# A change to a kernel

A Trainium2 kernel in raw Bass. Each change is traced through the code before it is run; then its result is given, and at the end why.

## The inputs

From the reference program:

~~~python
D_MODEL = 1024
BATCH = 1
SEQ = 512
DEPTH = 1
EPS = 1e-6
SSM_EXPAND = 2
D_INNER = SSM_EXPAND * D_MODEL
SSM_HEAD_DIM = 64
N_SSM_HEADS = D_INNER // SSM_HEAD_DIM
N_SSM_GROUPS = 4
D_STATE = 128
SSM_CONV = 4
SSM_CHUNK = 128
CONV_DIM = D_INNER + 2 * N_SSM_GROUPS * D_STATE
D_SC = D_MODEL
SC_CONV = 3
N_ATT_HEADS = 16
ATT_HEAD_DIM = 64
ATT_V_DIM = 64
Q_LORA = 384
KV_LORA = 256
N_IDX_HEADS = 8
D_IDX = 64
TOPK_MAX = 256
Q_BLOCK = 128
ATT_SCALE = ATT_HEAD_DIM ** -0.5
IDX_SCALE = (N_IDX_HEADS * D_IDX) ** -0.5
N_EXPERT_GROUPS = 4
EXPERTS_PER_GROUP = 4
N_EXPERTS = N_EXPERT_GROUPS * EXPERTS_PER_GROUP
D_EXPERT = 512
TOP_K_EXPERTS = 2
SPLIT_SIZES = (D_INNER, CONV_DIM, N_SSM_HEADS,
               D_SC, D_SC, D_SC,
               Q_LORA, KV_LORA, D_IDX, N_IDX_HEADS,
               D_MODEL, D_MODEL, D_MODEL)
SPLIT_POINTS = tuple(int(v) for v in np.cumsum(SPLIT_SIZES)[:-1])
N_IN = int(sum(SPLIT_SIZES))
F32 = jnp.float32
~~~

The reference program's inputs, by name, type and shape:

~~~text
x: float32 [1, 512, 1024]
norm1_g: float32 [1, 1024]
w_in: float32 [1, 1024, 12008]
ssm_conv_w: float32 [1, 4, 3072]
ssm_conv_b: float32 [1, 3072]
ssm_dt_bias: float32 [1, 32]
ssm_a_log: float32 [1, 32]
ssm_d: float32 [1, 32]
ssm_norm_g: float32 [1, 2048]
ssm_w_out: float32 [1, 2048, 1024]
sc_conv_w: float32 [1, 3, 1024]
sc_w_out: float32 [1, 1024, 1024]
att_q_norm_g: float32 [1, 384]
att_kv_norm_g: float32 [1, 256]
idx_k_norm_g: float32 [1, 64]
att_w_uq: float32 [1, 384, 16, 64]
idx_w_q: float32 [1, 384, 8, 64]
att_w_uk: float32 [1, 16, 64, 256]
att_w_uv: float32 [1, 16, 256, 64]
att_w_out: float32 [1, 1024, 1024]
mix_w_out: float32 [1, 1024, 1024]
norm2_g: float32 [1, 1024]
moe_w_group: float32 [1, 1024, 4]
moe_b_group: float32 [1, 4]
moe_w_expert: float32 [1, 1024, 16]
moe_b_expert: float32 [1, 16]
moe_w_gate: float32 [1, 16, 1024, 512]
moe_w_up: float32 [1, 16, 1024, 512]
moe_w_down: float32 [1, 16, 512, 1024]
final_norm_g: float32 [1024]
~~~

## The kernel

This version passes the check below. Parts that the changes do not touch are left out, as marked.

~~~python
from contextlib import ExitStack
import numpy as np
# ... lines 3 to 8 stand in the diff
P = 128
D = 1024
S = 512
KT = D // P
TT = S // P
EPS = 1e-6
D_INNER = 2048
# ... lines 16 to 22 left out
QT = Q_LORA // P
KV_LORA = 256
RT = KV_LORA // P
D_IDX = 64
# ... lines 27 to 33 left out
UNSEEN = -1e38
TAKEN = -3e38
EXPERTS = 16
# ... lines 37 to 42 stand in the diff
C_SC = C_KG + 1
C_CONV = C_SC + KT * SC_TAPS
C_NG = C_CONV + GROUPS * 6 * (TAPS + 1)
C_G2 = C_NG + D_INNER // P
NCOL = C_G2 + KT
# ... lines 48 to 52 left out
NROW = R_RB + EG + EXPERTS
class Marks:
    def __init__(self, eng, sem):
        self.eng, self.sem, self.n, self.base = eng, sem, 0, 0
    def mark(self, ins):
        ins.then_inc(self.sem, 1)
        self.n += 1
    def settle(self):
        self.eng.wait_ge(self.sem, self.base + self.n)
    def loop(self, i, per):
        self.before, self.per = self.n, per
        self.base, self.n = i * per + self.n, 0
    def end(self, reps):
        assert self.n == self.per, (self.n, self.per)
        self.base, self.n = 0, self.before + reps * self.per
def build(nc, t, debug=None):
    with ExitStack() as ctx:
        def sb(name, shape):
            return ctx.enter_context(nc.sbuf_tensor(name, shape, F32))
        sems = {}
        def sem(name):
            if name not in sems:
                sems[name] = ctx.enter_context(nc.semaphore(name))
            return sems[name]
        hT = sb("hT", [P, KT, S])
        gatedT = sb("gatedT", [P, KT, S])
        oT = sb("oT", [P, KT, S])
        WA = sb("WA", [P, 4096])
        WB = sb("WB", [P, 4096])
        WC = sb("WC", [P, 4096])
        WD = sb("WD", [P, 4096])
        arena = sb("arena", [P, 21504])
        cols = sb("cols", [P, NCOL])
        rows = sb("rows", [P, NROW])
        ident = sb("ident", [P, P])
        tri_le = sb("tri_le", [P, P])
        tri_gt = sb("tri_gt", [P, P])
        ones = sb("ones", [P, P])
        small = sb("small", [P, 256])
        dt_sb = sb("dt_sb", [P, TT, SSM_HEADS])
# ... lines 93 to 98 stand in the diff
            if len(shape) == 2:
                ap = ap.rearrange("p (a b) -> p a b", a=shape[0])
            if len(shape) == 3:
                ap = ap.rearrange("p (a b c) -> p a b c", a=shape[0], b=shape[1])
            return ap, at + n
        cqT, at = part(0, QT, S)
        kvn, at = part(at, TT, KV_LORA)
        kvnT, at = part(at, RT, S)
        kidxT, at = part(at, S)
        bias, at_att = part(at, P * (1 + 2 + 3 + 4))
        BIAS_AT = [0, P, 3 * P, 6 * P]
        x_sb, at = part(at_att, TT, D)
        kvraw, at = part(at, TT, KVC)
        qraw, at = part(at, TT, Q_LORA)
        kdup, at = part(at, TT, 2 * D_IDX)
        qiT, at = part(at, 4, S)
        relu, at = part(at, 2, S)
        sc_u, at = part(at, S + SC_TAPS - 1)
        sc_v, at = part(at, S)
        sc_w, at = part(at, S)
        assert at <= 21504
        qlatT, at = part(at_att, HQ * RT, S)
        probs, at = part(at, 4, S)
        PT, at = part(at, 2, TT, HQ * P)
# ... lines 123 to 128 left out
        ynT, at_local = part(0, D_INNER // P, S)
        xsT, at = part(at_local, 6, S)
        conv, at = part(at, 2, S)
        xdt, at = part(at, TT, S)
        xend, at = part(at, 2, S)
        y, at = part(at, TT, S)
        decay, at = part(at, 2, 4, P)
        da_tri, at = part(at, 2, 4, P)
        mix_m, at = part(at, 4, 4, P)
# ... lines 138 to 146 left out
        mergedT, at = part(at_local, KT, S)
        sig, at = part(at, 3, S)
        branch, at = part(at, 2, S)
        x2, at_moe = part(at, TT, D)
        w_merge = WA[:].rearrange("p (k n) -> p k n", k=32)
        w_gates = WB[:, 0:3072].rearrange("p (k j n) -> p k j n", k=KT, j=3)
# ... lines 153 to 170 stand in the diff
        wa_kv = WA[:, 0:KT * KVC].rearrange("p (k n) -> p k n", k=KT)
        wb_q = WB[:, 0:KT * Q_LORA].rearrange("p (k n) -> p k n", k=KT)
        wc_dt = WC[:, 0:KT * SSM_HEADS].rearrange("p (k n) -> p k n", k=KT)
        wd_idx = WD[:, 0:QT * 512].rearrange("p (k n) -> p k n", k=QT)
        w_sc = [w[:, 0:KT * 3 * P].rearrange("p (k j n) -> p k j n", k=KT, j=3) for w in (WA, WB)]
        ms = small[:, 0:4]
        rstd = small[:, 4:8]
        ms2 = small[:, 8:20]
        rstd2 = small[:, 20:32]
        m8 = small[:, 32:40]
        widx = small[:, 40:72].rearrange("p (t h) -> p t h", t=TT)
        powm = small[:, 72:84]
# ... lines 183 to 186 left out
        m16 = small[:, 100:104]
        r16 = small[:, 104:108]
# ... lines 189 to 191 left out
        def _(sp):
            sp.dma_start(x_sb, t["x"].rearrange("t p d -> p t d")).then_inc(sem("x_loaded"), 16)
            sp.dma_start(cols[:], t["cols"]).then_inc(sem("params_loaded"), 16)
            sp.dma_start(rows[:], t["rows"].broadcast_to([P, NROW])).then_inc(sem("params_loaded"), 16)
# ... lines 196 to 217 left out
            def load_group(g, first=False):
                if not first:
                    sp.wait_ge(sem("conv_in"), g * 6 - 2)
                sp.dma_start(WA[:], t["w_ssm_x"][g]).then_inc(sem("w_ssm_x_loaded"), 16)
                if not first:
                    sp.wait_ge(sem("conv_in"), g * 6)
                sp.dma_start(WB[:, 0:2048], t["w_ssm_bc"][g]).then_inc(sem("w_ssm_bc_loaded"), 16)
# ... lines 225 to 228 left out
                sp.dma_start(WC[:], t["w_z"][g]).then_inc(sem("w_z_loaded"), 16)
# ... lines 230 to 234 left out
            sp.dma_start(WA[:], t["w_merge"][0]).then_inc(sem("w_merge_loaded"), 16)
            sp.dma_start(WB[:, 0:3072], t["w_gates"][0]).then_inc(sem("w_gates_loaded"), 16)
            sp.wait_ge(sem("pair_done"), 12 * GROUPS - 8)
# ... lines 238 to 264 stand in the diff
            sp.wait_ge(sem("out_stored"), 16 * TT)
            if debug:
                debug(sp, sem, dict(oT=oT, ynT=ynT, x2=x2, hT=hT, cqT=cqT, kvn=kvn, kvnT=kvnT, kidxT=kidxT, bias=bias, gatedT=gatedT, dt_sb=dt_sb, ex_sb=ex_sb))
        @block.gpsimd
        def _(pool):
            def tri(ap, op, base, mult, step):
# ... lines 271 to 276 stand in the diff
            tri(ident[:], ALU.is_equal, 0, 1, -1)
            tri(tri_le[:], ALU.is_ge, 0, -1, 1)
            tri(tri_gt[:], ALU.is_gt, 0, 1, -1)
            pool.memset(bias[:, 0:P], 0.0).then_inc(sem("bias_zero"), 1)
            pool.wait_ge(sem("bias_zero"), 1)
            pool.affine_select(out=bias[:, 0:P], in_=bias[:, 0:P], compare_op=ALU.is_ge, fill=-BIG, base=0,
# ... lines 283 to 290 stand in the diff
                pool.affine_select(out=dg, in_=dg, compare_op=ALU.is_ge, fill=UNSEEN, base=0,
                                   pattern=[[-1, P]], channel_multiplier=1).then_inc(sem("score_hidden"), 1)
            own = Marks(pool, sem("pool_sc"))
            for u in range(2):
                pool.sem_inc(sem(f"sc_gated{u}"), 1)
            with pool.Fori(0, KT // 2) as i:
                own.loop(i, 2 * 7)
                for u in range(2):
# ... lines 299 to 314 left out
                    pool.tensor_copy(gatedT[:, 2 * i + u, :], sc_w).then_inc(sem(f"sc_gated{u}"), 1)
                own.end(KT // 2)
            with pool.Fori(0, GROUPS) as g:
# ... lines 318 to 324 left out
                for c in range(TT):
                    if c < TT - 1:
# ... lines 327 to 329 left out
                        ex = ex_sb[:, 1, c, bass.ds(g * GH, GH)].unsqueeze(2).to_broadcast([P, GH, HEAD])
                        pool.tensor_tensor(heads(xend[:, c % 2]), heads(xdt[:, c]), ex, ALU.mult).then_inc(sem("xend_ready"), 1)
                        triangle(2 * c + 2)
# ... lines 333 to 342 stand in the diff
            for k in range(KT):
                if k == 0:
# ... lines 345 to 348 left out
            for n, (w, cn, ready) in enumerate((
                    (wa_kv, KVC, "w_kv_loaded"), (wb_q, Q_LORA, "w_q_loaded"), (wc_dt, SSM_HEADS, "w_dt_loaded"))):
                pe.wait_ge(sem(ready), 16)
# ... lines 352 to 363 left out
            for j in range(QT + RT + 1):
# ... lines 365 to 367 left out
                for c in range(TT):
                    src = (qraw[:, c, j * P:(j + 1) * P] if j < QT else
# ... lines 370 to 386 left out
            for b in range(1, TT):
                for h in range(IDX_HEADS):
                    if n >= 2:
                        pe.wait_ge(sem("dots_taken"), n - 1)
                    half = slice(64 * (h % 2), 64 * (h % 2) + 64)
# ... lines 392 to 405 left out
            with pe.Fori(0, TT) as hg:
# ... lines 407 to 409 left out
                def half(h):
# ... lines 411 to 470 left out
                        pe.wait_ge(sem("y_taken"), g * 4 + j + 1)
# ... lines 472 to 531 left out
            pe.wait_ge(sem("y_taken"), 4 * GROUPS + 4)
            for u in range(2):
                pe.wait_ge(sem(f"sc_gated{u}"), KT // 2 + 1)
            with pe.Fori(0, KT) as n:
# ... lines 536 to 542 left out
                for j in range(3):
# ... lines 544 to 546 left out
                    ins.then_inc(sem("gate_done"), 1)
            pe.wait_ge(sem("w_mix_loaded"), 32)
            pe.wait_ge(sem("merged"), KT + 1)
            for b in range(8):
                c, half = b // 2, b % 2
# ... lines 552 to 554 left out
            pe.wait_ge(sem("h2_ready"), TT)
# ... lines 556 to 560 left out
            pe.wait_ge(sem("w_router_loaded"), 16)
            for c in range(TT):
                for k in range(KT):
# ... lines 564 to 588 stand in the diff
            for k in range(KT):
                act.wait_ge(sem("x_turned"), k + 1)
                act.activation(hT[:, k, :], psum[k][:], ACT.Copy, scale=cols[:, C_G1 + k:C_G1 + k + 1]).then_inc(sem("hT_ready"), 1)
            for c in range(TT):
                act.wait_ge(sem("kq_projected"), c + 1)
                act.activation(kvraw[:, c, :], psum[c][:, 0:KVC], ACT.Copy).then_inc(sem("kv_taken"), 1)
            for c in range(TT):
                act.wait_ge(sem("kq_projected"), TT + c + 1)
                act.activation(qraw[:, c, :], psum[4 + c][:, 0:Q_LORA], ACT.Copy).then_inc(sem("q_taken"), 1)
            act.wait_ge(sem("dtabs_ready"), 1)
            act.activation(da_sb[:], da_sb[:], ACT.Exp, scale=-1.0).then_inc(sem("dtexp_ready"), 1)
            act.activation(rows[:, R_ALOG:R_ALOG + SSM_HEADS], rows[:, R_ALOG:R_ALOG + SSM_HEADS], ACT.Exp).then_inc(sem("dtexp_ready"), 1)
            for j in range(QT + RT + 1):
                act.wait_ge(sem("latents_turned"), j + 1)
                src = psum[4 + j % 4][:]
# ... lines 604 to 668 left out
            act.sem_inc(sem("y_taken"), 4)
# ... lines 670 to 673 left out
            with act.Fori(0, GROUPS) as g:
                for j in range(6):
                    act.wait_ge(sem("conv_out"), g * 6 + j + 1)
                    act.activation(xsT[:, j, :], conv[:, j % 2], ACT.Silu,
                                   bias=cols[:, bass.ds(C_CONV + TAPS + g * 30 + j * 5, 1)]).then_inc(sem("conv_ready"), 1)
                for c in range(TT):
                    act.wait_ge(sem("pair_done"), g * 12 + c + 1)
                    act.activation(sz[:, c, :], psum[6 + c % 2][:], ACT.Silu).then_inc(sem("pair_taken"), 1)
                act.wait_ge(sem("b_turned"), g + 1)
                act.activation(b_tok, psum[4][:], ACT.Copy).then_inc(sem("btok_ready"), 1)
# ... lines 684 to 687 left out
                for j in range(4):
                    act.wait_ge(sem("y_turned"), g * 4 + j + 1)
                    act.activation(ynT[:, bass.ds(g * 4 + j, 1), :].rearrange("p o s -> p (o s)"), psum[j][:], ACT.Copy,
                                   scale=cols[:, bass.ds(C_NG + g * 4 + j, 1)]).then_inc(sem("y_taken"), 1)
            act.sem_inc(sem("gate_taken"), 3)
            with act.Fori(0, KT) as n:
                for j in range(3):
                    act.wait_ge(sem("gate_done"), n * 3 + j + 1)
                    act.wait_ge(sem("branch_taken"), n * 3 + j + 1)
                    act.activation(sig[:, j, :], psum[3 + j][:], ACT.Sigmoid).then_inc(sem("gate_taken"), 1)
            for k in range(KT):
                act.wait_ge(sem("h2_turned"), k + 1)
                act.activation(h2T[:, k, :], psum[k][:], ACT.Copy, scale=cols[:, C_G2 + k:C_G2 + k + 1]).then_inc(sem("h2T_ready"), 1)
            act.wait_ge(sem("rt_in"), 1)
# ... lines 702 to 715 stand in the diff
                own.settle()
            dve.tensor_scalar(ms, ms, 1.0 / D, EPS, ALU.mult, ALU.add).then_inc(sem("ms_ready"), 1)
            dve.wait_ge(sem("rstd_ready"), 1)
            for c in range(TT):
                dve.tensor_scalar(x_sb[:, c, :], x_sb[:, c, :], rstd[:, c:c + 1], None, ALU.mult).then_inc(sem("xn_ready"), 1)
# ... lines 721 to 729 left out
            for c in range(TT):
                own.mark(dve.tensor_tensor_reduce(sq[:, 0:Q_LORA], qraw[:, c, :], qraw[:, c, :], 1.0, 0.0, ALU.mult, ALU.add, ms2[:, c:c + 1]))
# ... lines 732 to 738 stand in the diff
                dve.wait_ge(sem("kq_projected"), 2 * TT + c + 1)
                own.mark(dve.tensor_tensor(dt_sb[:, c, :], psum[c][:, 0:SSM_HEADS], dtb, ALU.add))
            own.settle()
# ... lines 742 to 748 stand in the diff
                                                  in1=rows[:, R_KVG:R_KVG + KV_LORA], op0=ALU.mult, op1=ALU.mult))
                for u in range(2):
                    own.mark(dve.tensor_scalar(kdup[:, c, u * D_IDX:(u + 1) * D_IDX], kvraw[:, c, KV_LORA:KV_LORA + D_IDX],
                                               rstd2[:, 8 + c:9 + c], None, ALU.mult))
            own.settle()
            dve.tensor_scalar(widx, kvraw[:, :, KV_LORA + D_IDX:KVC], IDX_SCALE, None, ALU.mult).then_inc(sem("latents_scaled"), 3)
# ... lines 755 to 807 left out
            with dve.Fori(0, TT) as hg:
                def largest(s):
# ... lines 810 to 813 left out
                    dve.tensor_tensor_reduce(probs[:, s % 4, 0:n], psum[2 + s % 2][:, 0:n], bias[:, BIAS_AT[b]:BIAS_AT[b] + n],
                                             1.0, TAKEN, ALU.add, ALU.max, pmax[:, s % 4:s % 4 + 1]).then_inc(sem("logits_taken"), 1)
                    dve.wait_ge(sem("logits_taken"), hg * 16 + s + 1 + 2)
                    dve.tensor_scalar(nmax[:, s % 4:s % 4 + 1], pmax[:, s % 4:s % 4 + 1], -ATT_SCALE, None, ALU.mult).then_inc(sem("max_ready"), 1)
                def divide(s):
                    n = (s // HQ + 1) * P
                    dve.wait_ge(sem("exp_done"), hg * 16 + s + 1)
                    dve.reciprocal(pinv[:, s % 4:s % 4 + 1], psums[:, s % 4:s % 4 + 1]).then_inc(sem("pinv_ready"), 1)
                    dve.wait_ge(sem("pinv_ready"), hg * 16 + s + 1)
                    pr = probs[:, s % 4, 0:n]
                    dve.tensor_scalar(pr, pr, pinv[:, s % 4:s % 4 + 1], None, ALU.mult).then_inc(sem("probs_ready"), 1)
                def take_olat(b):
                    for r in range(RT):
                        dve.wait_ge(sem("olat_done"), hg * 8 + 2 * b + r + 1)
# ... lines 828 to 835 left out
                take_olat(TT - 1)
            dve.wait_ge(sem("head_done"), 14 * TT)
# ... lines 838 to 844 stand in the diff
                    w = [cols[:, bass.ds(C_CONV + k + g * 30 + j * 5, 1)] for k in range(TAPS)]
                    a, src = conv[:, j % 2], psum[j][:]
# ... lines 847 to 867 left out
                for c in range(TT):
# ... lines 869 to 872 left out
                    if c < TT - 1:
# ... lines 874 to 876 left out
                        else:
# ... lines 878 to 881 left out
                            dve.tensor_tensor(state, state, psum[5][:], ALU.add).then_inc(sem("state_ready"), 1)
# ... lines 883 to 896 left out
                dve.tensor_scalar(m16, m16, 1.0 / 512, EPS, ALU.mult, ALU.add).then_inc(sem("yms_ready"), 1)
                dve.wait_ge(sem("yrstd_ready"), g + 1)
                for c in range(TT):
                    dve.tensor_scalar(y[:, c], y[:, c], r16[:, c:c + 1], None, ALU.mult).then_inc(sem("yn_ready"), 1)
                own.end(GROUPS)
# ... lines 902 to 908 stand in the diff
                for j in range(3):
                    dve.wait_ge(sem("branch_done"), n * 3 + j + 1)
# ... lines 911 to 913 left out
                    if j == 1:
                        own.mark(dve.tensor_tensor(branch[:, 0], branch[:, 0], branch[:, 1], ALU.add))
                        own.settle()
                    if j == 2:
# ... lines 918 to 925 stand in the diff
                a = x2[:, c, half * 512:(half + 1) * 512]
                own.mark(dve.tensor_tensor(a, a, psum[b][:], ALU.add))
            own.settle()
            def mean_squares(name):
                for c in range(TT):
# ... lines 931 to 938 stand in the diff
                own.mark(ins)
                own.settle()
            def b4(ap, inner):
                return ap.unsqueeze(len(ap.shape)).to_broadcast(list(ap.shape) + [inner])
# ... lines 943 to 948 left out
            def r4(j):
                return rsc[:, j, 0:TT * 4].rearrange("p (c g) -> p c g", c=TT)
# ... lines 951 to 957 stand in the diff
            dve.wait_ge(sem("logits_out"), 1)
            do(dve.tensor_copy(glog, logits[:, :, 0:EG]))
            do(dve.tensor_reduce(gmax, glog, AX_X, ALU.max))
            dve.tensor_tensor(gx, glog, b4(gmax, 4), ALU.subtract).then_inc(sem("rt_in"), 1)
# ... lines 962 to 970 left out
            dve.tensor_tensor(rsc[:, 10, 0:TT], l2, l1, ALU.subtract).then_inc(sem("rt_in"), 1)
            dve.wait_ge(sem("rt_exp"), 2)
            do(dve.tensor_reduce(pg, r4(2), AX_X, ALU.add))
            do(dve.tensor_scalar(g1, rsc[:, 10, 0:TT], 1.0, None, ALU.add))
# ... lines 975 to 1001 stand in the diff
                                         op0=ALU.mult, op1=ALU.mult).then_inc(sem("out_ready"), 1)
def heads(ap):
# ... lines 1004 to 1013 left out
    at = np.cumsum([0] + sizes)
# ... lines 1015 to 1065 left out
~~~

## The check

Each version is built for the chip and then run in the instruction-level simulator with its race detector on. The run must end, and the outputs must be finite and agree with the reference within bounds. A version can fail by a data race, a semaphore race, a deadlock, NaN or inf, wrong values, a read of memory that it has not written, or a refusal by the build. The simulator fills memory that was never written with NaN and refuses most reads of bytes that still belong to an earlier tile.

## Change 1, to the kernel above

~~~diff
--- before.py
+++ after.py
@@ -3,6 +3,8 @@
 import concourse.bass as bass
 from concourse import mybir
 F32 = mybir.dt.float32
+U32 = mybir.dt.uint32
+I32 = mybir.dt.int32
 ALU = mybir.AluOpType
 ACT = mybir.ActivationFunctionType
 AX_X = mybir.AxisListType.X
@@ -37,6 +39,8 @@
 EG = 4
 F_EXP = 512
 FT = F_EXP // P
+EXTRA = 7
+TILES = EXPERTS + EXTRA
 C_G1 = 0
 C_QG = C_G1 + KT
 C_KG = C_QG + QT
@@ -93,6 +97,13 @@
         da_sb = sb("da_sb", [P, TT, SSM_HEADS])
         ex_sb = sb("ex_sb", [P, 3, TT, SSM_HEADS])
         psum = [ctx.enter_context(nc.psum_tensor(f"bank{b}", [P, 512], F32)) for b in range(8)]
+        h2_dram = nc.dram_tensor("h2_dram", (S, D), F32, kind="Internal").ap()
+        y_dram = nc.dram_tensor("y_dram", (TILES * P, D), F32, kind="Internal").ap()
+        token_of = ctx.enter_context(nc.sbuf_tensor("token_of", [P, 24], U32))
+        slot_of = ctx.enter_context(nc.sbuf_tensor("slot_of", [P, 2, TT], U32))
+        extra_of = ctx.enter_context(nc.sbuf_tensor("extra_of", [P, 8], I32))
+        place_now = ctx.enter_context(nc.sbuf_tensor("place_now", [P, 1], U32))
+        iota_i = ctx.enter_context(nc.sbuf_tensor("iota_i", [P, P + TT], I32))
         def part(at, *shape):
             n = int(np.prod(shape))
             ap = arena[:, at:at + n]
@@ -153,18 +164,33 @@
         w_mix = [w[:].rearrange("p (k n) -> p k n", k=KT) for w in (WC, WD)]
         h2, at = part(0, TT, D)
         h2T = hT
-        hidT, at = part(at, FT, S)
-        sg, at = part(at, 2, S)
-        assert at <= at_local
+        f_flat, o_flat = (b[:].rearrange("p k s -> p (k s)") for b in (gatedT, oT))
+        w_exp = [[w.rearrange("p (k n) -> p k n", k=k) for w, k in zip(ws, (KT, KT, FT))]
+                 for ws in ((WA[:], WB[:], WC[:]), (f_flat, o_flat, arena[:, 4096:8192]))]
+        gath, at = part(at_local, 2, D)
+        hgT, at = part(at, 2, KT, P)
+        sg, at = part(at, F_EXP)
+        hid, at = part(at, F_EXP)
+        hidT, at = part(at, FT, P)
+        yt, at = part(at, D)
+        assert at <= at_moe - TT * D
+        pick = arena[:, at_local:at_local + 4 * D].rearrange("p (u m d) -> p u m d", u=2, m=2)
         w_router = WD[:, 0:KT * (EG + EXPERTS)].rearrange("p (k n) -> p k n", k=KT)
         final_g = WD[:, 1024:1024 + D]
-        w_gate = WA[:].rearrange("p (k n) -> p k n", k=KT)
-        w_up = WB[:].rearrange("p (k n) -> p k n", k=KT)
-        w_down = WC[:].rearrange("p (k n) -> p k n", k=FT)
         NR = EG + EXPERTS
         rt = at_moe
         logits, rt = part(rt, TT, NR)
-        rsc, rt = part(rt, 24, TT * EXPERTS)
+        rsc, rt = part(rt, 22, TT * EXPERTS)
+        first, second, chosen, place, ahead, beyond, big = (rsc[:, j, :].rearrange("p (c e) -> p c e", c=TT) for j in (1, 2, 19, 20, 21, 8, 9))
+        count, extras, upto = (rsc[:, 18, 16 * j:16 * j + 16] for j in range(3))
+        tile_at, place_at = (rsc[:, 4, 8 * j:8 * j + 8].rearrange("p (m c) -> p m c", m=2) for j in range(2))
+        extra_at = rsc[:, 4, 16:24]
+        iota_row, rt = part(rt, P)
+        one_extra, rt = part(rt, EXTRA, EXPERTS)
+        token_id, rt = part(rt, TT)
+        at_one = 2048
+        one_hot = WD[:, at_one:at_one + 8 * P].rearrange("p (a j) -> p a j", a=8)
+        tile_hot = WD[:, at_one + 8 * P:at_one + 8 * P + 8 * 24].rearrange("p (a j) -> p a j", a=8)
         assert rt <= 21504
         sc_in = oT[:].rearrange("p k s -> p (k s)")[:, 0:6 * S].rearrange("p (a b c) -> p a b c", a=2, b=3)
         sq = WD[:, 3072:4096]
@@ -238,27 +264,60 @@
             sp.dma_start(WC[:], t["w_mix"][0]).then_inc(sem("w_mix_loaded"), 16)
             sp.wait_ge(sem("y_taken"), 4 * GROUPS + 4)
             sp.dma_start(WD[:], t["w_mix"][1]).then_inc(sem("w_mix_loaded"), 16)
-            sp.dma_start(x2, t["x"].rearrange("t p d -> p t d")).then_inc(sem("x2_loaded"), 16)
+            sp.dma_start(x2, t["x"].rearrange("t p d -> p t d")).then_inc(sem("x_loaded"), 16)
             with sp.Fori(1, KT) as n:
                 sp.wait_ge(sem("branch_done"), n * 3)
                 sp.dma_start(WA[:], t["w_merge"][n]).then_inc(sem("w_merge_loaded"), 16)
                 sp.wait_ge(sem("gate_done"), n * 3)
                 sp.dma_start(WB[:, 0:3072], t["w_gates"][n]).then_inc(sem("w_gates_loaded"), 16)
+            def flat(ap):
+                return ap.rearrange("p k n -> p (k n)")
             sp.wait_ge(sem("branch_done"), KT * 3)
-            sp.dma_start(WA[:], t["w_gate"][0]).then_inc(sem("w_gate_loaded"), 16)
+            sp.dma_start(WA[:], t["w_gate"][0]).then_inc(sem("w_gate0_loaded"), 16)
+            sp.dma_start(flat(w_exp[1][0]), t["w_gate"][1]).then_inc(sem("w_gate1_loaded"), 16)
             sp.wait_ge(sem("gate_done"), KT * 3)
-            sp.dma_start(WB[:], t["w_up"][0]).then_inc(sem("w_up_loaded"), 16)
+            sp.dma_start(WB[:], t["w_up"][0]).then_inc(sem("w_up0_loaded"), 16)
+            sp.dma_start(flat(w_exp[1][1]), t["w_up"][1]).then_inc(sem("w_up1_loaded"), 16)
+            sp.dma_start(flat(w_exp[1][2]), t["w_down"][1]).then_inc(sem("w_down1_loaded"), 16)
             sp.wait_ge(sem("mix_done"), 8)
-            sp.dma_start(WC[:], t["w_down"][0]).then_inc(sem("w_down_loaded"), 16)
+            sp.dma_start(WC[:], t["w_down"][0]).then_inc(sem("w_down0_loaded"), 16)
             sp.dma_start(WD[:, 0:KT * (EG + EXPERTS)], t["w_router"]).then_inc(sem("w_router_loaded"), 16)
-            sp.dma_start(WD[:, 1024:1024 + D], t["final_g"].broadcast_to([P, D])).then_inc(sem("final_g_loaded"), 16)
-            with sp.Fori(1, EXPERTS) as e:
-                sp.wait_ge(sem("gate_up_done"), e * 8 - 1)
-                sp.dma_start(WA[:], t["w_gate"][e]).then_inc(sem("w_gate_loaded"), 16)
-                sp.wait_ge(sem("gate_up_done"), e * 8)
-                sp.dma_start(WB[:], t["w_up"][e]).then_inc(sem("w_up_loaded"), 16)
-                sp.wait_ge(sem("down_done"), e * 8)
-                sp.dma_start(WC[:], t["w_down"][e]).then_inc(sem("w_down_loaded"), 16)
+            sp.dma_start(final_g, t["final_g"].broadcast_to([P, D])).then_inc(sem("final_g_loaded"), 16)
+            sp.wait_ge(sem("h2_ready"), TT)
+            sp.dma_start(h2_dram.rearrange("(c p) d -> p c d", p=P), h2).then_inc(sem("h2_stored"), 16)
+            for at_row, n in ((EXPERTS, TT), (EXPERTS + TT, EXTRA - TT)):
+                sp.dma_start(y_dram[at_row * P:(at_row + n) * P, :].rearrange("(c p) d -> p c d", p=P), h2[:, 0:n, :]).then_inc(sem("rows_filled"), 16)
+            sp.wait_ge(sem("rows_filled"), 32)
+            sp.sem_inc(sem("e_y_stored"), 16)
+            sp.sem_inc(sem("x_y_stored"), 16)
+            def reload(T, u):
+                sp.wait_ge(sem("e_gate_done"), T + 1)
+                sp.dma_start(flat(w_exp[u][0]), t["w_gate"][T + 2]).then_inc(sem(f"w_gate{u}_loaded"), 16)
+                sp.wait_ge(sem("e_up_done"), T + 1)
+                sp.dma_start(flat(w_exp[u][1]), t["w_up"][T + 2]).then_inc(sem(f"w_up{u}_loaded"), 16)
+                sp.wait_ge(sem("e_down_done"), 2 * T + 2)
+                sp.dma_start(flat(w_exp[u][2]), t["w_down"][T + 2]).then_inc(sem(f"w_down{u}_loaded"), 16)
+            def store_rows(T, slot, pre):
+                sp.wait_ge(sem(pre + "y_taken"), 2 * T + 2 + 2)
+                sp.dma_start(y_dram[bass.ds(slot * P, P), :], yt).then_inc(sem(pre + "y_stored"), 16)
+            with sp.Fori(0, EXPERTS // 2 - 1) as i:
+                for u in range(2):
+                    reload(2 * i + u, u)
+                    store_rows(2 * i + u, 2 * i + u, "e_")
+            for T in (EXPERTS - 2, EXPERTS - 1):
+                store_rows(T, T, "e_")
+            sp.wait_ge(sem("planned"), 1)
+            n_extra = sp.value_load(extra_of[0:1, 7:8], min_val=0, max_val=EXTRA)
+            with sp.Fori(0, EXTRA) as x:
+                with sp.If(x < n_extra):
+                    e = sp.value_load(extra_of[0:1, bass.ds(x, 1)], min_val=0, max_val=EXPERTS - 1)
+                    sp.wait_ge(sem("x_y_stored"), x * 16 + 16)
+                    for w, b in zip(("w_gate", "w_up", "w_down"), w_exp[0]):
+                        sp.dma_start(flat(b), t[w][bass.ds(e, 1)].rearrange("o p n -> p (o n)")).then_inc(sem("x_w_loaded"), 16)
+                    store_rows(x, x + EXPERTS, "x_")
+            sp.wait_ge(sem("e_y_stored"), EXPERTS * 16 + 16)
+            sp.wait_ge(sem("x_y_stored"), n_extra * 16 + 16)
+            sp.sem_inc(sem("rows_stored"), 1)
             for c in range(TT):
                 sp.wait_ge(sem("out_ready"), c + 1)
                 sp.dma_start(t["out"][c], x2[:, c, :]).then_inc(sem("out_stored"), 16)
@@ -271,6 +330,8 @@
                 pool.affine_select(out=ap, in_=ones[:], compare_op=op, fill=0.0, base=base,
                                    pattern=[[step, P]], channel_multiplier=mult).then_inc(sem("consts_ready"), 1)
             pool.memset(ones[:], 1.0).then_inc(sem("ones_ready"), 1)
+            pool.iota(iota_i[:, 0:P], pattern=[[1, P]], base=0, channel_multiplier=0).then_inc(sem("iota_ready"), 1)
+            pool.iota(iota_i[:, P:], pattern=[[P, TT]], base=0, channel_multiplier=1).then_inc(sem("iota_ready"), 1)
             pool.memset(powm, -0.5).then_inc(sem("ones_ready"), 1)
             pool.memset(sc_u, 0.0).then_inc(sem("ones_ready"), 1)
             pool.wait_ge(sem("ones_ready"), 3)
@@ -283,8 +344,8 @@
                                pattern=[[-1, P]], channel_multiplier=1).then_inc(sem("consts_ready"), 1)
             pool.wait_ge(sem("ms_ready"), 1)
             pool.tensor_tensor(rstd, ms, powm[:, 0:4], ALU.pow).then_inc(sem("rstd_ready"), 1)
-            pool.wait_ge(sem("ms2_ready"), 1)
-            pool.tensor_tensor(rstd2, ms2, powm[:, 0:12], ALU.pow).then_inc(sem("rstd2_ready"), 1)
+            pool.wait_ge(sem("ms_ready"), 2)
+            pool.tensor_tensor(rstd2, ms2, powm[:, 0:12], ALU.pow).then_inc(sem("rstd_ready"), 1)
             for b in range(1, TT):
                 pool.wait_ge(sem("score_ready"), b)
                 dg = bias[:, BIAS_AT[b] + b * P:BIAS_AT[b] + (b + 1) * P]
@@ -333,10 +394,39 @@
                         triangle(2 * c + 3)
                 pool.wait_ge(sem("yms_ready"), g + 1)
                 pool.tensor_tensor(r16, m16, powm[:, 0:4], ALU.pow).then_inc(sem("yrstd_ready"), 1)
-            pool.wait_ge(sem("ms3_ready"), 1)
-            pool.tensor_tensor(rstd, ms, powm[:, 0:4], ALU.pow).then_inc(sem("rstd3_ready"), 1)
-            pool.wait_ge(sem("ms4_ready"), 1)
-            pool.tensor_tensor(rstd, ms, powm[:, 0:4], ALU.pow).then_inc(sem("rstd4_ready"), 1)
+            pool.wait_ge(sem("ms_ready"), 3)
+            pool.tensor_tensor(rstd, ms, powm[:, 0:4], ALU.pow).then_inc(sem("rstd_ready"), 1)
+            pool.wait_ge(sem("planned"), 1)
+            pool.wait_ge(sem("h2_stored"), 16)
+            for T in range(EXPERTS + 1):
+                if T >= 2:
+                    pool.wait_ge(sem("e_hg_turned"), T - 1)
+                pool.indirect_dma_start(out=gath[:, T % 2, :], out_offset=None, in_=h2_dram,
+                                        in_offset=bass.IndirectOffsetOnAxis(ap=token_of[:, T:T + 1], axis=0)
+                                        ).then_inc(sem(f"e_hg{T % 2}_loaded"), 16)
+            pool.wait_ge(sem("e_hg_turned"), EXPERTS + 1)
+            pool.sem_inc(sem("place_ready"), 1)
+            n_extra = pool.value_load(extra_of[0:1, 7:8], min_val=0, max_val=EXTRA)
+            with pool.Fori(0, EXTRA) as x:
+                with pool.If(x < n_extra):
+                    pool.wait_ge(sem("x_hg_turned"), x + 1)
+                    pool.tensor_tensor(r16, r16, r16, ALU.add)
+                    pool.tensor_copy(place_now[:], token_of[:, bass.ds(x + EXPERTS, 1)]).then_inc(sem("place_ready"), 1)
+                    pool.wait_ge(sem("place_ready"), x + 2)
+                    pool.tensor_tensor(m16, m16, m16, ALU.add)
+                    pool.indirect_dma_start(out=gath[:, 0, :], out_offset=None, in_=h2_dram,
+                                            in_offset=bass.IndirectOffsetOnAxis(ap=place_now[:, 0:1], axis=0)
+                                            ).then_inc(sem("x_hg0_loaded"), 16)
+            pool.wait_ge(sem("rows_stored"), 1)
+            for c in range(TT):
+                if c >= 2:
+                    pool.wait_ge(sem("rows_added"), 2 * c - 2)
+                for m in range(2):
+                    pool.indirect_dma_start(out=pick[:, c % 2, m, :], out_offset=None, in_=y_dram,
+                                            in_offset=bass.IndirectOffsetOnAxis(ap=slot_of[:, m, c:c + 1], axis=0)
+                                            ).then_inc(sem(f"rows{c % 2}_loaded"), 16)
+            pool.wait_ge(sem("ms_ready"), 4)
+            pool.tensor_tensor(rstd, ms, powm[:, 0:4], ALU.pow).then_inc(sem("rstd_ready"), 1)
         @block.tensor
         def _(pe):
             pe.wait_ge(sem("consts_ready"), 3)
@@ -564,25 +654,58 @@
                     ins = pe.matmul(psum[7][:, c * NR:(c + 1) * NR], h2T[:, k, c * P:(c + 1) * P], w_router[:, k, :],
                                     start=k == 0, stop=k == KT - 1)
             ins.then_inc(sem("routed"), 1)
-            pe.wait_ge(sem("logits_out"), 1)
-            with pe.Fori(0, EXPERTS) as e:
+            pe.wait_ge(sem("chosen"), 1)
+            for c in range(TT):
+                for d in range(c + 1):
+                    pe.matmul(psum[4][:, c * EXPERTS:(c + 1) * EXPERTS], (tri_le if d == c else ones)[:], chosen[:, d, :],
+                              start=d == 0, stop=d == c)
+            for c in range(TT):
+                ins = pe.matmul(psum[4][:, TT * EXPERTS:(TT + 1) * EXPERTS], ones[:], chosen[:, c, :], start=c == 0, stop=c == TT - 1)
+            ins.then_inc(sem("counted"), 1)
+            pe.wait_ge(sem("one_hot_ready"), 8)
+            for a in range(8):
+                ins = pe.matmul(psum[5][:, 0:24], one_hot[:, a, :], tile_hot[:, a, :], start=a == 0, stop=a == 7)
+            ins.then_inc(sem("placed"), 1)
+            def turn_tokens(T, u, loaded, pre):
+                pe.wait_ge(sem(f"{pre}hg{u}_loaded"), loaded)
+                pe.wait_ge(sem(pre + "hgT_ready"), T + 1)
+                for k in range(KT):
+                    ins = pe.transpose(psum[2 + k // 4][:, k % 4 * P:(k % 4 + 1) * P], gath[:, u, k * P:(k + 1) * P], ident[:])
+                ins.then_inc(sem(pre + "hg_turned"), 1)
+            def expert_tile(T, u, pre, loads, between):
+                pe.wait_ge(sem(pre + "hgT_ready"), T + 2)
+                for j, name in enumerate(("gate", "up")):
+                    pe.wait_ge(sem(loads[j][0]), loads[j][1])
+                    pe.wait_ge(sem(pre + ("sg_ready", "hid_ready")[j]), T + 1)
+                    for k in range(KT):
+                        ins = pe.matmul(psum[j][:], hgT[:, u, k, :], w_exp[u][j][:, k, :], start=k == 0, stop=k == KT - 1)
+                    ins.then_inc(sem(f"{pre}{name}_done"), 1)
+                between()
+                pe.wait_ge(sem(pre + "hid_ready"), T + 2)
+                pe.wait_ge(sem(pre + "hidT_ready"), T + 1)
                 for f in range(FT):
-                    for j, (w, ready) in enumerate(((w_gate, "w_gate_loaded"), (w_up, "w_up_loaded"))):
-                        if f == 0:
-                            pe.wait_ge(sem(ready), e * 16 + 16)
-                        pe.wait_ge(sem("hid_ready"), e * 4 + f + 1)
-                        for k in range(KT):
-                            ins = pe.matmul(psum[2 * j + f % 2][:], w[:, k, f * P:(f + 1) * P], h2T[:, k, :], start=k == 0, stop=k == KT - 1)
-                        ins.then_inc(sem("gate_up_done"), 1)
-                pe.wait_ge(sem("w_down_loaded"), e * 16 + 16)
-                pe.wait_ge(sem("hid_ready"), e * 4 + 4 + 2)
-                for b in range(8):
-                    c, half = b // 2, b % 2
-                    pe.wait_ge(sem("down_taken"), e * 8 + b + 1)
+                    ins = pe.transpose(psum[4][:, f * P:(f + 1) * P], hid[:, f * P:(f + 1) * P], ident[:])
+                ins.then_inc(sem(pre + "hid_turned"), 1)
+                pe.wait_ge(sem(pre + "hidT_ready"), T + 2)
+                pe.wait_ge(sem(loads[2][0]), loads[2][1])
+                for half in range(2):
+                    pe.wait_ge(sem(pre + "y_taken"), 2 * T + half + 1)
                     for f in range(FT):
-                        ins = pe.matmul(psum[4 + b % 4][:], hidT[:, f, c * P:(c + 1) * P], w_down[:, f, half * 512:(half + 1) * 512],
+                        ins = pe.matmul(psum[5 + half][:], hidT[:, f, :], w_exp[u][2][:, f, half * 512:(half + 1) * 512],
                                         start=f == 0, stop=f == FT - 1)
-                    ins.then_inc(sem("down_done"), 1)
+                    ins.then_inc(sem(pre + "down_done"), 1)
+            pe.wait_ge(sem("planned"), 1)
+            turn_tokens(0, 0, 16, "e_")
+            with pe.Fori(0, EXPERTS // 2) as i:
+                for u in range(2):
+                    T = 2 * i + u
+                    expert_tile(T, u, "e_", [(f"w_{w}{u}_loaded", i * 16 + 16) for w in ("gate", "up", "down")],
+                                lambda: turn_tokens(T + 1, 1 - u, i * 16 + 16 + 16 * u, "e_"))
+            n_extra = pe.value_load(extra_of[0:1, 7:8], min_val=0, max_val=EXTRA)
+            with pe.Fori(0, EXTRA) as x:
+                with pe.If(x < n_extra):
+                    turn_tokens(x, 0, x * 16 + 16, "x_")
+                    expert_tile(x, 0, "x_", [("x_w_loaded", x * 48 + 48)] * 3, lambda: None)
         @block.scalar
         def _(act):
             act.wait_ge(sem("params_loaded"), 32)
@@ -702,14 +825,32 @@
             act.activation(rsc[:, 2, 0:16], rsc[:, 1, 0:16], ACT.Exp).then_inc(sem("rt_exp"), 1)
             act.wait_ge(sem("rt_in"), 2)
             act.activation(rsc[:, 10, 0:4], rsc[:, 10, 0:4], ACT.Exp).then_inc(sem("rt_exp"), 1)
-            with act.Fori(0, EXPERTS) as e:
-                for f in range(FT):
-                    act.wait_ge(sem("gate_up_done"), e * 8 + 2 * f + 1)
-                    act.wait_ge(sem("hid_ready"), e * 4 + f + 1)
-                    act.activation(sg[:, f % 2, :], psum[f % 2][:], ACT.Silu).then_inc(sem("sg_ready"), 1)
+            def expert_tile(T, pre):
+                act.wait_ge(sem(pre + "gate_done"), T + 1)
+                act.wait_ge(sem(pre + "hid_ready"), T + 1)
+                act.activation(sg, psum[0][:], ACT.Silu).then_inc(sem(pre + "sg_ready"), 1)
+                act.wait_ge(sem(pre + "hid_turned"), T + 1)
+                act.activation(hidT.rearrange("p f j -> p (f j)"), psum[4][:], ACT.Copy).then_inc(sem(pre + "hidT_ready"), 1)
+                for half in range(2):
+                    act.wait_ge(sem(pre + "down_done"), 2 * T + half + 1)
+                    if half == 0:
+                        act.wait_ge(sem(pre + "y_stored"), T * 16 + 16)
+                    act.activation(yt[:, half * 512:(half + 1) * 512], psum[5 + half][:], ACT.Copy).then_inc(sem(pre + "y_taken"), 1)
+            act.wait_ge(sem("planned"), 1)
+            for pre in ("e_", "x_"):
+                act.sem_inc(sem(pre + "sg_ready"), 1)
+                act.sem_inc(sem(pre + "hidT_ready"), 1)
+                act.sem_inc(sem(pre + "y_taken"), 2)
+            with act.Fori(0, EXPERTS) as T:
+                expert_tile(T, "e_")
+            act.wait_ge(sem("e_y_stored"), EXPERTS * 16 + 16)
+            n_extra = act.value_load(extra_of[0:1, 7:8], min_val=0, max_val=EXTRA)
+            with act.Fori(0, EXTRA) as x:
+                with act.If(x < n_extra):
+                    expert_tile(x, "x_")
         @block.vector
         def _(dve):
-            own = Marks(dve, sem("dve_pre"))
+            own = Marks(dve, sem("dve_own"))
             dve.wait_ge(sem("x_loaded"), 16)
             for c in range(TT):
                 own.mark(dve.tensor_tensor_reduce(sq, x_sb[:, c, :], x_sb[:, c, :], 1.0, 0.0, ALU.mult, ALU.add, ms[:, c:c + 1]))
@@ -732,7 +873,7 @@
                 own.settle()
             own.mark(dve.tensor_scalar(ms2[:, 0:4], ms2[:, 0:4], 1.0 / Q_LORA, EPS, ALU.mult, ALU.add))
             own.mark(dve.tensor_scalar(ms2[:, 4:8], ms2[:, 4:8], 1.0 / KV_LORA, EPS, ALU.mult, ALU.add))
-            dve.tensor_scalar(ms2[:, 8:12], ms2[:, 8:12], 1.0 / D_IDX, EPS, ALU.mult, ALU.add).then_inc(sem("ms2_ready"), 1)
+            dve.tensor_scalar(ms2[:, 8:12], ms2[:, 8:12], 1.0 / D_IDX, EPS, ALU.mult, ALU.add).then_inc(sem("ms_ready"), 1)
             own.settle()
             dtb = rows[:, R_DTB:R_DTB + SSM_HEADS]
             for c in range(TT):
@@ -742,7 +883,7 @@
             own.mark(dve.tensor_scalar(da_sb[:], dt_sb[:], -1.0, None, ALU.mult))
             own.settle()
             dve.tensor_tensor(da_sb[:], da_sb[:], dt_sb[:], ALU.max).then_inc(sem("dtabs_ready"), 1)
-            dve.wait_ge(sem("rstd2_ready"), 1)
+            dve.wait_ge(sem("rstd_ready"), 2)
             for c in range(TT):
                 own.mark(dve.tensor_scalar(qraw[:, c, :], qraw[:, c, :], rstd2[:, c:c + 1], None, ALU.mult))
                 own.mark(dve.scalar_tensor_tensor(out=kvn[:, c, :], in0=kvraw[:, c, 0:KV_LORA], scalar=rstd2[:, 4 + c:5 + c],
@@ -838,7 +979,6 @@
             dve.sem_inc(sem("cb_ready"), 1)
             dve.sem_inc(sem("m_ready"), 2)
             dve.sem_inc(sem("off_taken"), 1)
-            own = Marks(dve, sem("dve_ssd"))
             with dve.Fori(0, GROUPS) as g:
                 own.loop(i=g, per=6 * 3 + 3 * TT + 3 + 2)
                 for j in range(6):
@@ -902,7 +1042,6 @@
             dve.wait_ge(sem("y_taken"), 4 * GROUPS + 4)
             dve.sem_inc(sem("branch_taken"), 3)
             dve.sem_inc(sem("merged"), 1)
-            own = Marks(dve, sem("dve_merge"))
             with dve.Fori(0, KT) as n:
                 own.loop(n, 1)
                 dve.wait_ge(sem("merged"), n + 1)
@@ -918,8 +1057,7 @@
                         dve.tensor_tensor(mergedT[:, bass.ds(n, 1), :].rearrange("p o s -> p (o s)"), branch[:, 0], branch[:, 1],
                                           ALU.add).then_inc(sem("merged"), 1)
                 own.end(KT)
-            own = Marks(dve, sem("dve_post"))
-            dve.wait_ge(sem("x2_loaded"), 16)
+            dve.wait_ge(sem("x_loaded"), 32)
             for b in range(8):
                 c, half = b // 2, b % 2
                 dve.wait_ge(sem("mix_done"), b + 1)
@@ -931,8 +1069,8 @@
                     own.mark(dve.tensor_tensor_reduce(h2[:, c, :], x2[:, c, :], x2[:, c, :], 1.0, 0.0, ALU.mult, ALU.add, ms[:, c:c + 1]))
                 own.settle()
                 dve.tensor_scalar(ms, ms, 1.0 / D, EPS, ALU.mult, ALU.add).then_inc(sem(name), 1)
-            mean_squares("ms3_ready")
-            dve.wait_ge(sem("rstd3_ready"), 1)
+            mean_squares("ms_ready")
+            dve.wait_ge(sem("rstd_ready"), 3)
             for c in range(TT):
                 dve.tensor_scalar(h2[:, c, :], x2[:, c, :], rstd[:, c:c + 1], None, ALU.mult).then_inc(sem("h2_ready"), 1)
             def do(ins):
@@ -951,7 +1089,6 @@
             r1, gmax, l1, l2, pg, g1, g2 = (rsc[:, 11 + j, 0:TT] for j in range(7))
             glog, ohg, t4, ing, oh1, oh2, gx, t4b = (r4(j) for j in (0, 3, 4, 5, 6, 7, 1, 8))
             big16 = rsc[:, 18, :].rearrange("p (c j g) -> p c j g", c=TT, j=4)
-            comb = rsc[:, 19, :].rearrange("p (c e) -> p c e", c=TT)
             dve.wait_ge(sem("routed"), 1)
             dve.tensor_tensor(logits, psum[7][:, 0:TT * NR].rearrange("p (c n) -> p c n", c=TT),
                               rows[:, R_RB:R_RB + NR].unsqueeze(1).to_broadcast([P, TT, NR]), ALU.add).then_inc(sem("logits_out"), 1)
@@ -975,27 +1112,89 @@
             do(dve.tensor_tensor(g1, g1, pg, ALU.mult))
             do(dve.reciprocal(g1, g1))
             do(dve.tensor_tensor(g2, g1, rsc[:, 10, 0:TT], ALU.mult))
-            do(dve.tensor_tensor(oh1, oh1, b4(g1, 4), ALU.mult))
-            do(dve.tensor_tensor(oh2, oh2, b4(g2, 4), ALU.mult))
-            do(dve.tensor_tensor(oh1, oh1, oh2, ALU.add))
-            for j in range(4):
-                do(dve.tensor_tensor(comb[:, :, 4 * j:4 * j + 4], oh1, b4(ohg[:, :, j], 4), ALU.mult))
-            dve.sem_inc(sem("hid_ready"), 2)
-            dve.sem_inc(sem("down_taken"), 4)
-            with dve.Fori(0, EXPERTS) as e:
-                for f in range(FT):
-                    dve.wait_ge(sem("gate_up_done"), e * 8 + 2 * f + 2)
-                    dve.wait_ge(sem("sg_ready"), e * 4 + f + 1)
-                    dve.tensor_tensor(hidT[:, f, :], sg[:, f % 2, :], psum[2 + f % 2][:], ALU.mult).then_inc(sem("hid_ready"), 1)
-                for b in range(8):
-                    c, half = b // 2, b % 2
-                    a = x2[:, c, half * 512:(half + 1) * 512]
-                    dve.wait_ge(sem("down_done"), e * 8 + b + 1)
-                    dve.scalar_tensor_tensor(out=a, in0=psum[4 + b % 4][:], scalar=comb[:, c, bass.ds(e, 1)], in1=a,
-                                             op0=ALU.mult, op1=ALU.add).then_inc(sem("down_taken"), 1)
-            dve.wait_ge(sem("down_taken"), 8 * EXPERTS + 4)
-            mean_squares("ms4_ready")
-            dve.wait_ge(sem("rstd4_ready"), 1)
+            for m, oh in ((first, oh1), (second, oh2)):
+                for j in range(4):
+                    own.mark(dve.tensor_tensor(m[:, :, 4 * j:4 * j + 4], oh, b4(ohg[:, :, j], 4), ALU.mult))
+            own.settle()
+            dve.tensor_tensor(chosen, first, second, ALU.add).then_inc(sem("chosen"), 1)
+            dve.wait_ge(sem("iota_ready"), 2)
+            own.mark(dve.tensor_copy(iota_row, iota_i[:, 0:P]))
+            own.mark(dve.tensor_copy(token_id, iota_i[:, P:]))
+            own.settle()
+            dve.wait_ge(sem("counted"), 1)
+            own.mark(dve.tensor_scalar(place, psum[4][:, 0:TT * EXPERTS].rearrange("p (c e) -> p c e", c=TT), -1.0, None, ALU.add))
+            do(dve.tensor_copy(count, psum[4][:, TT * EXPERTS:(TT + 1) * EXPERTS]))
+            own.mark(dve.tensor_scalar(ahead, place, float(P), None, ALU.is_ge))
+            do(dve.tensor_scalar(extras, count, float(P), None, ALU.is_gt))
+            own.mark(dve.tensor_scalar(beyond, ahead, 1.0, None, ALU.mult))
+            for j in (2, 3):
+                own.mark(dve.scalar_tensor_tensor(out=ahead, in0=place, scalar=float(j * P), in1=ahead, op0=ALU.is_ge, op1=ALU.add))
+                do(dve.scalar_tensor_tensor(out=extras, in0=count, scalar=float(j * P), in1=extras, op0=ALU.is_gt, op1=ALU.add))
+            do(dve.tensor_tensor_scan(upto, ones[:, 0:EXPERTS], extras, 0.0, ALU.mult, ALU.add))
+            own.mark(dve.scalar_tensor_tensor(out=extras, in0=upto, scalar=EXPERTS - 1.0, in1=extras, op0=ALU.add, op1=ALU.subtract))
+            own.mark(dve.scalar_tensor_tensor(out=place, in0=ahead, scalar=-float(P), in1=place, op0=ALU.mult, op1=ALU.add))
+            own.settle()
+            do(dve.tensor_tensor(extras, extras, iota_row[:, 0:EXPERTS], ALU.subtract))
+            def over_tokens(ap):
+                return ap.unsqueeze(1).to_broadcast([P, TT, EXPERTS])
+            do(dve.tensor_tensor(beyond, beyond, over_tokens(extras), ALU.mult))
+            do(dve.tensor_tensor(ahead, ahead, beyond, ALU.add))
+            do(dve.tensor_tensor(ahead, ahead, over_tokens(iota_row[:, 0:EXPERTS]), ALU.add))
+            for j, m in enumerate((first, second)):
+                for src, out in ((ahead, tile_at), (place, place_at)):
+                    do(dve.tensor_tensor(big, m, src, ALU.mult))
+                    do(dve.tensor_reduce(out[:, j, :], big, AX_X, ALU.add))
+            for j in range(2):
+                for c in range(TT):
+                    own.mark(dve.tensor_scalar(tile_hot[:, 4 * j + c, :], iota_row[:, 0:24], tile_at[:, j, c:c + 1], token_id[:, c:c + 1],
+                                               ALU.is_equal, ALU.mult))
+                    own.settle()
+                    dve.tensor_scalar(one_hot[:, 4 * j + c, :], iota_row, place_at[:, j, c:c + 1], None,
+                                      ALU.is_equal).then_inc(sem("one_hot_ready"), 1)
+            own.mark(dve.scalar_tensor_tensor(out=slot_of[:], in0=tile_at, scalar=float(P), in1=place_at, op0=ALU.mult, op1=ALU.add))
+            xe = one_extra
+            do(dve.tensor_tensor(xe, upto.unsqueeze(1).to_broadcast([P, EXTRA, EXPERTS]),
+                                 iota_row[:, 0:EXTRA].unsqueeze(2).to_broadcast([P, EXTRA, EXPERTS]), ALU.is_le))
+            do(dve.tensor_reduce(extra_at[:, 0:EXTRA], xe, AX_X, ALU.add))
+            own.mark(dve.tensor_copy(extra_of[:, 0:EXTRA], extra_at[:, 0:EXTRA]))
+            own.mark(dve.tensor_copy(extra_of[:, 7:8], upto[:, EXPERTS - 1:EXPERTS]))
+            own.settle()
+            dve.wait_ge(sem("placed"), 1)
+            dve.tensor_copy(token_of[:], psum[5][:, 0:24]).then_inc(sem("planned"), 1)
+            for pre in ("e_", "x_"):
+                dve.sem_inc(sem(pre + "hgT_ready"), 1)
+                dve.sem_inc(sem(pre + "hid_ready"), 1)
+            dve.sem_inc(sem("x_hg_turned"), 1)
+            def take_tokens(T, u, pre, credit=0):
+                dve.wait_ge(sem(pre + "hg_turned"), T + 1 + credit)
+                for b in range(2):
+                    gain = cols[:, C_G2 + 4 * b:C_G2 + 4 * b + 4].unsqueeze(2).to_broadcast([P, 4, P])
+                    ins = dve.tensor_tensor(hgT[:, u, 4 * b:4 * b + 4, :], psum[2 + b][:].rearrange("p (k j) -> p k j", k=4), gain, ALU.mult)
+                ins.then_inc(sem(pre + "hgT_ready"), 1)
+            def hidden(T, pre):
+                dve.wait_ge(sem(pre + "up_done"), T + 1)
+                dve.wait_ge(sem(pre + "sg_ready"), T + 2)
+                dve.tensor_tensor(hid, sg, psum[1][:], ALU.mult).then_inc(sem(pre + "hid_ready"), 1)
+            take_tokens(0, 0, "e_")
+            with dve.Fori(0, EXPERTS // 2) as i:
+                for u in range(2):
+                    hidden(2 * i + u, "e_")
+                    take_tokens(2 * i + u + 1, 1 - u, "e_")
+            n_extra = dve.value_load(extra_of[0:1, 7:8], min_val=0, max_val=EXTRA)
+            with dve.Fori(0, EXTRA) as x:
+                with dve.If(x < n_extra):
+                    take_tokens(x, 0, "x_", credit=1)
+                    hidden(x, "x_")
+            for c in range(TT):
+                dve.wait_ge(sem(f"rows{c % 2}_loaded"), 32 * (c // 2) + 32)
+                for m, share in ((0, g1), (1, g2)):
+                    if c + m:
+                        dve.wait_ge(sem("rows_added"), 2 * c + m)
+                    dve.scalar_tensor_tensor(out=x2[:, c, :], in0=pick[:, c % 2, m, :], scalar=share[:, c:c + 1], in1=x2[:, c, :],
+                                             op0=ALU.mult, op1=ALU.add).then_inc(sem("rows_added"), 1)
+            dve.wait_ge(sem("rows_added"), 2 * TT)
+            mean_squares("ms_ready")
+            dve.wait_ge(sem("rstd_ready"), 4)
             dve.wait_ge(sem("final_g_loaded"), 16)
             for c in range(TT):
                 dve.scalar_tensor_tensor(out=x2[:, c, :], in0=x2[:, c, :], scalar=rstd[:, c:c + 1], in1=final_g,
~~~

### Trace

1. The hunks in order.
 - Names: `U32`, `I32`, `EXTRA = 7`, `TILES = 23`.
 - Tensors: `h2_dram`, `y_dram`, `token_of`, `slot_of`, `extra_of`, `place_now`, `iota_i`.
 - Arena: `gath`, `hgT`, `sg`, `hid`, `hidT`, `yt`, `pick`, `w_exp`, and routing scratch in `rsc` and WD.
 - SP: weight double buffering (`reload`), `store_rows`, extras under `If`, `rows_stored`.
 - Pool: iotas, merged `ms_ready`/`rstd_ready`, 17 gathers, extra gathers, row picks.
 - PE: counting (bank 4), placing (bank 5), token turns (banks 2, 3), gate/up (0, 1), hidden turn (4), down (5, 6).
 - ACT: `sg`, `hidT`, `yt`. DVE: one `Marks`, plan, `take_tokens`, `hidden`, final additions.

2. Space. In bytes: three 16384 buffers, four W buffers of 16384 and the arena's 86016 make 200704. `cols` has 180 columns, 720 bytes. The four constants take 2048, `small` 1024, and `dt_sb`, `da_sb`, `ex_sb` 2560, giving 207056 plus `rows`. The additions are 96 + 32 + 32 + 4 + 528 = 692. The Trainium skill's page "SBUF — State Buffer" gives about 208 KiB usable. That leaves about 5,000 bytes for `rows`, whose length is in left-out lines. Its visible members (dt, A log, 256 gains, 20 router entries) are near 1.4 KB, so the sum appears to fit.

3. Arena map. `at_local` is 8192. `gath` is 8192..10240, `hgT` 10240..12288, `sg` to 12800, `hid` to 13312, `hidT` to 13824, `yt` to 14848. `x2` begins at 14848, so the assert holds with equality. Scratch starts at 18944 and ends at 20676, below 21504. `pick` is 8192..12288, laid over `gath` and `hgT`. This overlay is examined in step 9.

4. Merged semaphores. Could `x_loaded` 32 be met early? The second load is issued after `y_taken`, long after the first completed, so 32 means both. `ms_ready` takes values 1, 2, 3, 4, each answered by `rstd_ready` before DVE goes on. `Marks.loop` sets base to `i * per + self.n`, and `end` restores `before + reps * per`, so one object can span the loops.

5. Routing values. `tri_le` keeps p <= j, so count minus one is the place. With `ahead` = 1, `beyond * (upto + 15 - extras - e) + ahead + e` gives 16 plus the exclusive prefix. With `ahead` = 0 it gives e. 1024 assignments allow at most 7 extras. `one_extra` counts experts with `upto <= x`, the right expert. `token_id` is 128c + p, matching `h2_dram`. `g1`, `g2` sit in rows 16 and 17, untouched by rows 1, 2, 4, 8, 9, 18 to 21. Nothing wrong appears in the arithmetic.

6. Weights. `w_gate1` overwrites `gatedT` after `branch_done` 24; `w_up1` and `w_down1` overwrite `oT` and `ynT`, also after it. Reload T=0 waits `e_gate_done` 1, `e_up_done` 1, `e_down_done` 2. T=13 loads expert 15. PE waits i*16+16, reaching 128 at i=7; each buffer semaphore has only one load in flight. Stores wait `e_y_taken` 4 at T=0 and 34 at T=15; ACT makes 2 + 32 = 34. This closes.

7. Main loop on DVE and PE. DVE credits `e_hgT_ready` with 1. Turn 0 waits 1, take 0 makes 2, tile 0 waits 2. At T=7, turn 8 waits `e_hg0_loaded` 80: gathers 0, 2, 4, 6, 8 give 80. At T=15, turn 16 waits slot 0 at 7*16+32 = 144, nine gathers. Pool issues T=16 after `e_hg_turned` 15. No deadlock. `take_tokens` marks only its second half; the VectorE queue is strict FIFO, and the kernel already publishes `ms2` that way. Tile T's `hgT` half was last read by tile T-2, finished before `e_up_done` T.

8. The last trip. At i=7, u=1, DVE runs `hidden(15)` and then `take_tokens(16, 0, "e_")`. It reads banks 2 and 3 and writes `hgT[:, 0]`, columns 10240..11264, raising `e_hgT_ready` to 18. Who waits for 18? Turn 16 waits T+1 = 17 and tile 15 waits T+2 = 17. There is no tile 16, so no `e_` wait observes this last DVE work.

9. Does another chain order it before `pick`? `pick[:, 1, 0, :]` starts at 8192 + 2048 = 10240, exactly `hgT[:, 0]`. Pool issues that gather at c=1, where `if c >= 2` skips the `rows_added` wait. Its guard is `rows_stored`. With no extras, SP raises that after `e_y_stored` 272, hence ACT's tile 15, hence PE's down matmuls, hence `e_hid_ready` 17. That last increment belongs to `hidden(15)`, issued before `take_tokens(16)`. Pool's own `e_hg_turned` 17 is PE's increment, which starts the DVE work rather than ending it. `x_y_stored` 16 is a credit. So DVE's write of 10240..11264 and the indirect DMA's write of the same bytes are unordered.

10. Do extras repair that? For x=0, DVE's `take_tokens(0, 0, "x_", credit=1)` follows the orphan, so the chain to `rows_stored` then covers the pick. But PE's turn for x=0 writes banks 2 and 3 after `x_hg0_loaded` 16 and `x_hgT_ready` 1. The latter was credited by DVE before the main loop. The gather behind the former needs `e_hg_turned` 17, the `x_hg_turned` credit and `place_ready`. None says DVE has finished reading banks 2 and 3 in `take_tokens(16)`. PE's write is unordered with that read. The page "PSUM — Partial Sum Buffer" says the hardware does not arbitrate same-bank, same-quadrant access; an explicit guard is needed.

11. Other extra-phase handovers. Bank 0 is covered by `e_hidT_ready` 17, bank 1 by `e_hid_ready` 17, bank 4 by `e_hidT_ready` 17. Banks 5 and 6 are covered because `x_hidT_ready` 2 comes from ACT after its tile 15. `yt` is covered by `e_y_stored` 272. WA reloads follow store 15's `e_y_taken` 34. `place_now` is rewritten only after `x_hg_turned`. The unused seventeenth turn is the only hole.

12. Weighing. The arithmetic, counts and space show no certain fault. The missing observation of `e_hgT_ready` 18 leaves an SBUF write-write conflict when there are no extras and a PSUM conflict when there are some. One arises for any routing. In time the DVE instruction probably finishes much earlier, so values could look right, but a detector working from ordering should report it. The forecast is a data race; the remaining doubt is how the detector judges distant accesses.

Verdict before the run: it fails with a data race (chance of passing: 17 in 100).

### Result

The version failed with a data race.

~~~text
RaceCondition: Single-core race (core 0)
WRITE(arena) without proper synchronization with prior op WRITE(arena) which is DVE instruction #1123, but this WRITE is only synchronized with DVE instructions through #1122. The current op is SDMA packets on SWDGE queue 0 (qPoolDynamic) engines 0,1,2,3,4,5,6,7,8,9,10,11,12,13,14,15 (#19 on engine 0).
Prior Instruction I-4254 : DVE TensorTensor wait:S[e_hg_turned]>=R[DVE_tmp_4249] out=[dt.float32@arena_set+10240:[[21504, 128], [1, 512]]] in=[dt.float32@bank2_set:[[512, 128], [1, 512]], dt.float32@cols_set+172:[[180, 128], [1, 4], [0, 128]]] op=AluOpType.mult 
Current Instruction I-746 :  PL DMACopy out=[dt.float32@arena_set+10240:[[21504, 128], [1, 1024]]] in=[dt.float32@y_dram_set:[[1024, 2944], [1, 1024]], dt.uint32@slot_of_set+1:[[8, 128], [1, 1]], R[Pool_last_index_744]] queue=qPoolDynamic mode=Copy oob_is_err=True cce_op=AluOpType.bypass single_packet=False ant_dge_precooked=False  update:S[rows1_loaded]+=16
~~~

## Trying a fix

Steps 8 and 9 found this fault. I-4254, DVE #1123, is the first half of `take_tokens(16, 0, "e_")`, writing `hgT[:, 0]` at 10240. I-746 is the `c=1`, `m=0` gather into `pick` at the same column. Its guards reach only DVE #1122.

~~~diff
--- before.py
+++ after.py
@@ -406,4 +406,5 @@
                                         ).then_inc(sem(f"e_hg{T % 2}_loaded"), 16)
             pool.wait_ge(sem("e_hg_turned"), EXPERTS + 1)
+            pool.wait_ge(sem("e_hgT_ready"), EXPERTS + 2)
             pool.sem_inc(sem("place_ready"), 1)
             n_extra = pool.value_load(extra_of[0:1, 7:8], min_val=0, max_val=EXTRA)
~~~

One credit and 17 takes bring `e_hgT_ready` to 18, so the wait is reachable, and all 17 gathers are issued before it. It orders every `pick` gather after the last `hgT` write. Standing before `place_ready`, it also holds back the first extra gather, hence the next PE write of banks 2 and 3, which mends step 10. No space is added. A second fault in the extra phase or the row picks remains possible. Chance of passing: 80 in 100.

The patched version passed the check.

The run confirms that the added Pool wait clears the reported race; the patched version was not run on a chip. It cures the fault and gives up only the overlap of Pool's first extra steps with DVE's last take. The forecast's "after the last `hgT` write" holds without extras; with them an `x_` take writes last, ordered by `rows_stored`. A wait just before the `pick` loop would mend the reported race, not step 10's. The runs likely never reached step 10's clash, so its mending rests on the reading of the code.

## Why change 1 failed

The rule is that another engine, or a DMA that another engine issues, may reuse bytes, or a bank in the same quadrant, only after an increment that shows their last use complete has been waited for, directly or through a chain of waits. The Trainium skill's architecture page calls unsynchronized concurrent access a real hazard. `take_tokens` raises `e_hgT_ready` on its second half, behind the first on VectorE's FIFO queue, so one wait covers both halves.

Before the change the expert loop turned no tokens ahead, and DVE ended it with a wait for `down_taken` 8 * 16 + 4 = 132, the full count.

A late DVE write would spoil gathered rows, yet the gather starts only after tile 15's remaining work and store, so harm on a chip is unclear (not run).

The trace in hindsight. The forecast was right, by the real cause. Steps 8 and 9 decided it, and they hold. The message's stride of 180 confirms step 2's column count. The result settles the doubt in step 12 about distant accesses. Step 10's clash on banks 2 and 3 was not reported; the report of the `pick` race suggests that likely no extras ran. The patched version passes with one Pool wait placed ahead of both uses. Step 2's size of `rows` rested on left-out lines. Step 4 is wrong in one detail: after the second `ms_ready` DVE goes on with the `dt_sb` and `da_sb` work and waits for `rstd_ready` 2 only later. That wait still comes before the third `ms_ready`, so step 4's conclusion stands.

To carry over. When a pipelined loop runs one prefetch past its last tile, check that some wait, direct or through a chain, covers that extra stage's last work before its buffer or PSUM banks are reused by another engine or a DMA, on both the zero-extras and the extras path.
